# A change to a kernel

A Trainium2 kernel in Tile. Each change is traced through the code before it is run; then its result is given, and at the end why.

## The inputs

From the reference program:

~~~python
D_MODEL = 2048
BATCH = 1
SEQ = 256
DEPTH = 1
CHUNK = 64
NORM_EPS = 1e-6
RW_HEAD_DIM = 64
RW_WIDTH = D_MODEL // 2
RW_HEADS = RW_WIDTH // RW_HEAD_DIM
RW_DECAY_LORA = 96
RW_A_LORA = 96
RW_GATE_LORA = 256
RW_LN_EPS = 64e-5
RW_COLS = 3 * RW_WIDTH + RW_DECAY_LORA + RW_A_LORA + RW_GATE_LORA
RET_HEADS = 8
RET_QK_DIM = 128
RET_V_DIM = 256
RET_QK_WIDTH = RET_HEADS * RET_QK_DIM
RET_V_WIDTH = RET_HEADS * RET_V_DIM
RET_COLS = 2 * RET_QK_WIDTH + 2 * RET_V_WIDTH
ROPE_BASE = 10000.0
GATE_COLS = 2 * D_MODEL
IN_COLS = RW_COLS + RET_COLS + GATE_COLS
N_GROUPS = 4
EXPERTS_PER_GROUP = 8
N_EXPERTS = N_GROUPS * EXPERTS_PER_GROUP
TOP_K = 2
EXPERT_FF = 512
MOE_BLOCK = 128
kernel_name = 'hybrid_rwkv7_retention_hmoe_block'
~~~

The reference program's inputs, by name, type and shape:

~~~text
x: float32 [1, 256, 2048]
norm1_g: float32 [1, 2048]
w_in: float32 [1, 2048, 13760]
mu_shift: float32 [1, 3520]
rw_w0: float32 [1, 1024]
rw_w2: float32 [1, 96, 1024]
rw_a0: float32 [1, 1024]
rw_a2: float32 [1, 96, 1024]
rw_g2: float32 [1, 256, 1024]
rw_k_k: float32 [1, 1024]
rw_k_a: float32 [1, 1024]
rw_r_k: float32 [1, 1024]
rw_lnx_g: float32 [1, 1024]
rw_lnx_b: float32 [1, 1024]
ret_norm_g: float32 [1, 2048]
w_up_a: float32 [1, 1024, 2048]
w_up_b: float32 [1, 2048, 2048]
w_out: float32 [1, 2048, 2048]
norm2_g: float32 [1, 2048]
w_group: float32 [1, 2048, 4]
b_group: float32 [1, 4]
w_expert: float32 [1, 2048, 32]
b_expert: float32 [1, 32]
e_gate: float32 [1, 32, 2048, 512]
e_up: float32 [1, 32, 2048, 512]
e_down: float32 [1, 32, 512, 2048]
final_norm_g: float32 [2048]
~~~

## The kernel

This version passes the check below. Parts that the changes do not touch are left out, as marked.

~~~python
import math
import numpy as np
import concourse.bass as bass
import concourse.tile as tile
from concourse import mybir
F32 = mybir.dt.float32
F32R = mybir.dt.float32r
BF16 = mybir.dt.bfloat16
I32 = mybir.dt.int32
AF = mybir.ActivationFunctionType
ALU = mybir.AluOpType
AX = mybir.AxisListType
P = 128
D = 2048
T = 256
KT = D // P
# ... lines 17 to 21 left out
GATE0 = 3520 + 6144
LG = [math.log1p(-(2.0 ** (-5.0 - h))) for h in range(8)]
KSCALE = 128.0 ** -0.5
RING = 3
W2 = 13
W3 = 2
PIECES = ((0, 512), (512, 512), (1024, 512), (1536, 256), (1792, 256))
V_MU, V_W0, V_A0, V_KK, V_KA, V_RK, V_LG, V_LB, V_RN, V_G1, V_G2, V_G2K, V_EPS = (
    0, 28, 36, 44, 52, 60, 68, 76, 84, 100, 116, 132, 148)
NV = 152
class Pool:
    def __init__(self, tc, **kw):
        self.cm = tc.tile_pool(**kw)
        self.pool = self.cm.__enter__()
    def tile(self, *a, **k):
        return self.pool.tile(*a, **k)
    def close(self):
# ... lines 39 to 45 stand in the diff
    def mx(name):
        return ps.tile([P, 512], F32, tag="mx", name=name, bufs=2)
    def rx(name):
# ... lines 49 to 65 stand in the diff
    hl = [hp.tile([P, 4, T], F32R, name=f"hl{i}") for i in range(4)]
# ... lines 67 to 77 stand in the diff
                nc.scalar.activation(hh[i][:, k, :], xts[i][:, k, :], AF.Copy, scale=g1)
                nc.vector.scalar_tensor_tensor(hl[i][:, k, :], xts[i][:, k, :], g1, hh[i][:, k, :].bitcast(F32),
                                               op0=ALU.mult, op1=ALU.subtract)
        for k in range(4 * i, 4 * i + 4):
            sq = rw.tile([P, T], F32, tag="S", name=f"sq{k}", bufs=2) if k else acc
            nc.scalar.activation(sq, xts[i][:, k % 4, :], AF.Square)
            if k:
# ... lines 85 to 90 stand in the diff
        for tb in range(2):
            nc.tensor.matmul(ssp[:, T + 2 * tb:T + 2 * tb + 2], acc[:, tb * P:tb * P + P], ones[:, 0:2], start=True,
                             stop=True)
        nc.scalar.activation(rs, ssp[:, :T + 4], AF.Sqrt, scale=1.0 / D, bias=col(V_EPS))
# ... lines 95 to 100 stand in the diff
            wh = whl.tile([P, 1024], F32R, tag="wh", name=f"wh{cnt[0]}")
            wl = whl.tile([P, 1024], F32R, tag="wl", name=f"wl{cnt[0]}")
            cnt[0] += 1
            wh, wl = (t[:, :w.shape[1] * n].rearrange("p (k c) -> p k c", c=n) for t in (wh, wl))
            nc.scalar.activation(wh, w, AF.Copy)
            nc.vector.tensor_sub(wl, w, wh.bitcast(F32))
# ... lines 107 to 164 stand in the diff
        if min(rows) == P:
            nc.vector.tensor_mul(raw[:, :, 1:], pt, rsb)
            nc.vector.tensor_sub(out, raw[:, :, :T], raw[:, :, 1:])
        else:
            r = min(rows)
            nc.vector.tensor_mul(raw[:r, :, 1:], pt[:r], rsb[:r])
            nc.vector.tensor_sub(out[:r], raw[:r, :, :T], raw[:r, :, 1:])
        for c in range(2):
# ... lines 173 to 197 stand in the diff
    def v2(t):
        return t.rearrange("p (c t) -> p c t", t=T)
    def c4(t):
        return t.rearrange("p q (c t) -> p q c t", t=64)
    def rwkv_pre(z, r, k, v, H):
# ... lines 203 to 209 stand in the diff
        def vc(base, q):
            return col(base + 2 * z + q)
        pw, pa = v2(mx(f"pw{z}")), v2(mx(f"pa{z}"))
        for q in range(2):
# ... lines 214 to 221 stand in the diff
        for q in range(2):
# ... lines 223 to 229 stand in the diff
        for e in range(2):
            nc.vector.tensor_mul(H["pcm"][:, :, js, e], tP[:, :, :, 64].rearrange("p q c -> p c q"),
                                 bones[:, 64 * e:64 * e + 1].unsqueeze(1).to_broadcast([P, 4, 2]))
        kk, s2, nrm = tA, tB, tB
# ... lines 234 to 243 stand in the diff
                                       op1=ALU.mult)
        nc.vector.tensor_mul(ar[:, :, :, 64:], c4(r), tP[:, :, :, 1:])
        nc.vector.tensor_mul(kk, kk, tD)
        nc.vector.tensor_mul(bk[:, :, :, 0:64], c4(kk), c4(tC))
        kp = tD
        for q in range(2):
            nc.vector.tensor_scalar(kp[:, q, :], tD[:, q, :], -1.0, vc(V_KA, q), op0=ALU.add, op1=ALU.mult)
        nc.vector.scalar_tensor_tensor(kp, kp, 1.0, k, op0=ALU.add, op1=ALU.mult)
        nc.vector.tensor_mul(bk[:, :, :, 64:], c4(kp), c4(tC))
        rk = tB
# ... lines 254 to 260 stand in the diff
                for c in range(2):
                    for q in range(2):
                        nc.tensor.matmul(pg[:, c, q, :], bk[s, q, 2 * cc + c, :], ar[s, q, 2 * cc + c, :],
                                         start=True, stop=True)
# ... lines 265 to 284 stand in the diff
                 UV=rw.tile([P, 4, 8, 64], F32, tag="UV", name=f"UV{hf}"),
                 M=rw.tile([P, 4, 8, P], F32, tag="M", name=f"M{hf}"),
# ... lines 287 to 297 stand in the diff
                              M[o, :, :, o].rearrange("s c h t -> s (c h) t"))
        nc.sync.dma_start(At, scr[0])
        nc.gpsimd.memset(Tn, 0.0)
        nc.gpsimd.memset(Tn.rearrange("p a b -> p (a b)")[:, ::33], 1.0)
        for s in range(31):
            n, m = 31 - s, s + 1
            tmp = rw.tile([64, 272], F32, tag="tt", name=f"tt{hf}_{s}", bufs=1)
            tv = tmp[:, :n * m].rearrange("p (a b) -> p a b", b=m)
# ... lines 306 to 320 stand in the diff
            for u in range(16):
# ... lines 322 to 335 stand in the diff
            pz = mx(f"pz{hf}{c}")[:64].rearrange("p (h x) -> p h x", x=64)
            for j in range(4):
                if c:
                    nc.tensor.matmul(pz[:, 2 * j:2 * j + 2, :], ar[:, j, c, 0:64], S[:, j], start=True, stop=False,
                                     skip_group_check=True)
                for e in range(2):
                    h = 2 * j + e
# ... lines 343 to 352 stand in the diff
                    nc.tensor.matmul(pS[:, j], BK[:, j, c, :], UV[:, c, 2 * j:2 * j + 2, :], start=True, stop=True)
                Sn = rw.tile([P, 4, 2, 64], F32, tag="S", name=f"S{hf}{c}", bufs=2)
                pcb = pcm[:, c].unsqueeze(3).to_broadcast([P, 4, 2, 64])
                if c:
                    nc.vector.tensor_add(Sn, pS, S)
                    nc.vector.tensor_mul(Sn, Sn, pcb)
                else:
                    nc.vector.tensor_mul(Sn, pS, pcb)
            py = mx(f"pY{hf}{c}")[:, :T].rearrange("p (j t) -> p j t", t=64)
            for j in range(4):
                if c:
                    nc.tensor.matmul(py[:, j, :], S[:, j], ar[:, j, c, 64:], start=True, stop=False,
                                     skip_group_check=True)
                for e in range(2):
                    h, s = 2 * j + e, slice(64 * e, 64 * e + 64)
# ... lines 368 to 392 stand in the diff
                    nc.tensor.matmul(pgt[:, q, :], lg[:, kq, q * P:q * P + P], lo[:, 2 + kq, :], start=kq == 0,
                                     stop=kq == 1)
            nc.vector.tensor_mul(oa[z], ym, pgt)
    def rotate(pt, name):
        t = rt.tile([P, 2, T], F32, tag=name[0], name=f"r{name}", bufs=2)
        nc.vector.tensor_mul(t, pt, rsb)
        sw = rt.tile([P, 2, T], F32, tag="sw", name=f"sw{name}", bufs=1)
        nc.sync.dma_start(sw[0:64], t[64:])
        nc.sync.dma_start(sw[64:], t[0:64])
        nc.vector.tensor_mul(t, t, cossin[:, 0:1, :].to_broadcast([P, 2, T]))
        nc.vector.tensor_mul(sw, sw, cossin[:, 1:2, :].to_broadcast([P, 2, T]))
# ... lines 404 to 409 stand in the diff
            c0 = RET0 + 2048 + 1024 * hf + 512 * j
            pv = proj_tm(w_in[:, c0:c0 + 512], KT, hsrc, f"v{hf}{j}")
# ... lines 412 to 446 stand in the diff
                nc.vector.tensor_mul(g, pts[e], rsb)
                s = rt.tile([P, 2, T], F32, tag="s2", name=f"sg{h}", bufs=1)
                nc.scalar.activation(s, g, AF.Sigmoid)
                nc.vector.tensor_mul(s, g, s)
# ... lines 451 to 495 stand in the diff
            return th[:, kt % 2, :], tl[:, kt % 2, :]
        return f
    mh = {}
    for b in range(4):
        pa = proj_cm(I["w_up_a"][:, 512 * b:512 * b + 512], 8, pair_src(oah), CT4, f"ua{b}")
        for j in range(2):
            nc.vector.tensor_mul(gates["a", b, j], pa[j], gates["a", b, j])
        pb = proj_cm(I["w_up_b"][:, 512 * b:512 * b + 512], 16, pair_src(obh), CT4, f"ub{b}")
        for j in range(2):
            ga, gb = gates["a", b, j], gates["b", b, j]
            nc.vector.tensor_mul(gb, pb[j], gb)
            nc.vector.tensor_add(ga, ga, gb)
            th, tl = gtile(f"mh{b}{j}", F32R), gtile(f"ml{b}{j}", F32R)
            nc.scalar.activation(th, ga, AF.Copy)
# ... lines 510 to 515 stand in the diff
    logits = logits_of(tc, env, wr, gtile)
    nc.sync.dma_start(x1, I["x"].rearrange("(b p) c -> p b c", p=P))
    for i, (c0, n) in enumerate(PIECES):
        cs = slice(c0, c0 + n)
        pts = proj_tm(I["w_out"][:, cs], KT, pair_src(mh), f"wo{i}", n)
        for tb in range(2):
            nc.vector.tensor_add(x1[:, tb, cs], x1[:, tb, cs], pts[tb])
            nc.scalar.activation(pts[tb], x1[:, tb, cs], AF.Square, accum_out=sq[:, tb, i:i + 1])
        if not i:
            nc.scalar.activation(env["junk"], sq[:, 0, 0:1], AF.Sqrt)
        for kt in range(c0 // P, (c0 + n) // P, 2):
# ... lines 527 to 532 stand in the diff
def logits_of(tc, env, wr, gtile):
    nc = tc.nc
    ps, x1, vec, ident = env["ps"], env["x1"], env["vec"], env["ident"]
    pl = env["pl"] = [ps.tile([P, 512], F32, tag="mx", name=f"pl{tb}", bufs=2) for tb in range(2)]
    def block(kt):
        pts = [ps.tile([P, T], F32, tag="rx", name=f"pt{kt + k}", bufs=2) for k in range(2)]
        ht = gtile(f"ht{kt}")
        for k in range(2):
            for tb in range(2):
                nc.tensor.transpose(pts[k][:, tb * P:tb * P + P], x1[:, tb, (kt + k) * P:(kt + k + 1) * P], ident)
        for k in range(2):
            g = vec[:, V_G2K + kt + k:V_G2K + kt + k + 1]
            if k:
                nc.vector.tensor_scalar(ht[:, k, :], pts[k], g, None, op0=ALU.mult)
# ... lines 547 to 553 left out
def route(tc, env):
    nc = tc.nc
    mo, ps, x1, xh = env["mo"], env["ps"], env["x1"], env["h2n"]
    vec, iota, pl = env["vec"], env["iota"], env["pl"]
    def mx(name):
        return ps.tile([P, 512], F32, tag="mx", name=name, bufs=2)
    def sm(name, *shape):
        return mo.tile([P, *shape], F32, name=name)
    r2 = sm("r2", 2)
    nc.vector.tensor_reduce(r2, env["ss"], axis=AX.X, op=ALU.add)
    nc.scalar.activation(r2, r2, AF.Sqrt, scale=1.0 / D, bias=vec[:, V_EPS:V_EPS + 1])
    nc.vector.reciprocal(r2, r2)
    lg = sm("lg", 2, 36)
    for tb in range(2):
# ... lines 568 to 576 left out
        nc.vector.tensor_tensor(e, v, bc(m.unsqueeze(2), 2, n), op=ALU.is_equal)
# ... lines 578 to 580 left out
        nc.vector.tensor_tensor(e, e, bc(mn.unsqueeze(2), 2, n), op=ALU.is_equal)
# ... lines 582 to 589 left out
    before, same = (mo.tile([P, 2, 8, 8], F32, tag="hh", name=n, bufs=2) for n in ("before", "same"))
    ea, eb = bc(ei.unsqueeze(3), 2, 8, 8), bc(ei.unsqueeze(2), 2, 8, 8)
    nc.vector.tensor_tensor(before, eb, ea, op=ALU.is_gt)
    nc.vector.tensor_tensor(same, eb, ea, op=ALU.is_equal)
# ... lines 594 to 596 left out
    nc.vector.tensor_reduce(pos, before, axis=AX.X, op=ALU.add)
# ... lines 598 to 601 left out
    pr = mx("pr")[:, :2 * NE].rearrange("p (b e) -> p b e", e=NE)
# ... lines 603 to 605 left out
    rk = sm("rk", 2, NE)
    nc.vector.tensor_scalar(rk, mf, -1e4, 1e4, op0=ALU.mult, op1=ALU.add)
    nc.vector.tensor_add(rk, rk, pr)
    for i in range(4):
        ks = slice(4 * i, 4 * i + 4)
        for tb in range(2):
            nc.scalar.activation(xh[:, tb, ks, :], x1[:, tb].rearrange("p (c k) -> p k c", k=KT)[:, ks, :], AF.Copy,
                                 scale=r2[:, tb:tb + 1])
    def weights():
        gx, gw, w1, w2 = sm("gx", 2, 4), sm("gw", 2), sm("w1", 2), sm("w2", 2)
# ... lines 616 to 627 left out
        nc.vector.tensor_scalar(w1, w2, 1.0, None, op0=ALU.add)
# ... lines 629 to 637 left out
        for tb in range(2):
# ... lines 639 to 647 left out
def experts(tc, I, env, out, rk, wt, tagp, weights=None):
    nc = tc.nc
    mo, ps, x1, xh = env["mo"], env["ps"], env["x1"], env["h2n"]
    vec, ident, iota = env["vec"], env["ident"], env["iota"]
    res = None
# ... lines 653 to 658 left out
    def mx(name):
        return ps.tile([P, 512], F32, tag="mx", name=tagp + name, bufs=2)
    def rx(name):
        return ps.tile([P, 512], F32, tag="rx", name=tagp + name, bufs=2)
    def pj(name):
        return ps.tile([P, 512], F32, tag="pj", name=tagp + name, bufs=4)
# ... lines 665 to 669 left out
        pt = mx(f"ht{e}")[:, :P].rearrange("p (k s) -> p k s", s=SL)
# ... lines 671 to 679 left out
        pt = mx(f"dt{name}")[:, :T].rearrange("p (b t) -> p b t", t=P)
        for tb in range(2):
# ... lines 682 to 686 left out
    for g in range(NG):
        es = slice(4 * g, 4 * g + 4)
        last = g == NG - 1
        Dg = mo.tile([P, 2, 4, SL], F32, tag="Dg", name=f"{tagp}Dg{g}", bufs=2)
        for tb in range(2):
# ... lines 692 to 708 left out
        for e4 in range(4):
# ... lines 710 to 727 left out
            if not e4:
                if weights and not g:
                    res = weights()
# ... lines 731 to 746 left out
            for k in range(4):
                t = chunk(f"{tagp}d{e}_{k}")
                nc.sync.dma_start(t, wd[:, k, :].rearrange("p (a b) -> p a b", a=4))
                for j in range(4):
                    nc.tensor.matmul(pd[32 * j:32 * j + 32, :], hT[:, k, :], t[:, j, :], start=k == 0, stop=k == 3,
                                     skip_group_check=True)
            for j in range(4):
                dst, src = Y4[sl, 512 * j:512 * j + 512], pd[32 * j:32 * j + 32, :]
# ... lines 755 to 758 left out
            if e4 == 3 or (last and e4 == 1):
                n = SL * e4 + SL
                for tb in range(2):
                    for j in range(4):
                        cs = slice(512 * j, 512 * j + 512)
# ... lines 764 to 770 left out
    def down(i):
        c0, n = PIECES[i]
        pd = pj(f"pdL{i}")
        for q, (wd, hT) in enumerate(hL):
            t = chunk(f"{tagp}dL{i}{q}")
            nc.sync.dma_start(t[:, :, :n], wd[:, :, c0:c0 + n])
            for k in range(4):
                o = 64 * q + 32 * (k % 2)
                nc.tensor.matmul(pd[o:o + 32, :n], hT[:, k, :], t[:, k, :n], start=k < 2, stop=k > 1,
                                 skip_group_check=True)
        YL = mo.tile([P, 512], F32, tag="XE", name=f"{tagp}YL{i}", bufs=4)
# ... lines 782 to 784 left out
    for i, (c0, n) in enumerate(PIECES):
        YL, cs = nxt, slice(c0, c0 + n)
        if i + 1 < len(PIECES):
            nxt = down(i + 1)
        for tb in range(2):
# ... lines 790 to 793 left out
        for tb in range(2):
            nc.vector.tensor_mul(env["oo"][tb][:, cs], x1[:, tb, cs], env["fg"][:, cs])
    sf = mo.tile([P, 2], F32, name=f"{tagp}sf")
    nc.vector.tensor_reduce(sf, env["ss"], axis=AX.X, op=ALU.add)
    nc.scalar.activation(sf, sf, AF.Sqrt, scale=1.0 / D, bias=vec[:, V_EPS:V_EPS + 1])
    nc.vector.reciprocal(sf, sf)
    for tb in range(2):
        for h in range(2):
            cs = slice(1024 * h, 1024 * h + 1024)
            for i in range(2):
                oc = env["oo"][tb][:, 1024 * h + 512 * i:1024 * h + 512 * i + 512]
                if i:
                    nc.scalar.activation(oc, oc, AF.Copy, scale=sf[:, tb:tb + 1])
                else:
                    nc.vector.tensor_scalar(oc, oc, sf[:, tb:tb + 1], None, op0=ALU.mult)
            nc.sync.dma_start(out[tb * P:tb * P + P, cs], env["oo"][tb][:, cs])
    return res
# ... lines 811 to 825 stand in the diff
        env["x1"] = env["x1p"].tile([P, 2, D], F32, name="x1")
        env["w2"] = Pool(tc, name="w2", bufs=W2, side="left", reuse_waits="tile")
        for nm, shape in (("iota", [P, 40]), ("tri", [P, 8, 8]), ("b36", [P, 36])):
            env[nm] = env["x1p"].tile(shape, F32, name=nm)
            nc.sync.dma_start(env[nm], C[nm].to_broadcast(shape) if nm == "b36" else C[nm])
        env["lt"] = env["x1p"].tile([P, P], BF16, name="lt")
        nc.sync.dma_start(env["lt"], C["lt"])
        env["ones16"] = env["x1p"].tile([P, P], BF16, name="ones16")
        nc.vector.memset(env["ones16"], 1.0)
    env["open_moe"] = open_moe
    phase1(tc, I, C, env, dbg)
# ... lines 837 to 844 stand in the diff
    rounds = nc.values_load(nr[0:1, 0:1], min_val=0, max_val=7)
# ... lines 846 to 852 stand in the diff
    i = np.arange(P)
    c["ident"] = np.eye(P, dtype=np.float32)
    c["bones"] = np.kron(np.eye(2), np.ones((64, 64))).astype(np.float32)
    s = i[:, None] % 64
    t = i[None, :] % 64
    c["mask"] = np.where(i[None, :] < 64, s < t, s <= t).astype(np.float32)
    d0 = np.ones((P, T), np.float32)
    d0[:, ::64] = 0
    c["d0"] = d0
    half = np.float32(64)
    inv = np.float32(10000.0) ** (-np.arange(64, dtype=np.float32) / half)
    ang = (np.arange(T, dtype=np.float32)[None, :] * inv[:, None]).astype(np.float32)
# ... lines 865 to 871 stand in the diff
    return c
def pack(inputs):
    g = {k: np.asarray(v) for k, v in inputs.items()}
    def cols(a):
        return np.ascontiguousarray(a.reshape(-1, P).T)
    vec = np.zeros((P, NV), np.float32)
    mu = g["mu_shift"][0]
    vec[:, V_MU:V_MU + 24] = cols(mu[:3072])
# ... lines 880 to 882 left out
    for base, nm in ((V_W0, "rw_w0"), (V_A0, "rw_a0"), (V_KK, "rw_k_k"), (V_KA, "rw_k_a"), (V_RK, "rw_r_k"),
                     (V_LG, "rw_lnx_g"), (V_LB, "rw_lnx_b"), (V_RN, "ret_norm_g"), (V_G1, "norm1_g")):
        a = cols(g[nm][0])
        vec[:, base:base + a.shape[1]] = a
# ... lines 887 to 892 left out
    for nm in ("w_in", "rw_w2", "rw_a2", "rw_g2", "w_up_a", "w_up_b", "w_out"):
        A[nm] = np.ascontiguousarray(g[nm][0])
    for nm in ("e_gate", "e_up", "e_down"):
# ... lines 896 to 903 left out
def kernel(**inputs):
# ... lines 905 to 908 left out
    arrays, I, C = {}, {}, {}
    for src, dst, pre in ((A, I, "in_"), (Cc, C, "cst_")):
        for name, a in src.items():
            arrays[f"{pre}{name}_dram"] = a
            dst[name] = nc.dram_tensor(f"{pre}{name}_dram", a.shape, mybir.dt.from_np(a.dtype),
# ... lines 914 to 919 left out
~~~

## The check

Each version is built for the chip and then run in the instruction-level simulator with its race detector on. The run must end, and the outputs must be finite and agree with the reference within bounds. A version can fail by a data race, a semaphore race, a deadlock, NaN or inf, wrong values, a read of memory that it has not written, or a refusal by the build. The simulator fills memory that was never written with NaN and refuses most reads of bytes that still belong to an earlier tile. Tile gives a tile its slot at its first write; tiles of one tag take their slots in the order in which the code first writes them, while other ready work may be reordered; a deadlock over slots is found when the kernel is built.

## Change 1, to the kernel above

~~~diff
--- before.py
+++ after.py
@@ -39,7 +39,7 @@
         self.cm.__exit__(None, None, None)
 def phase1(tc, I, C, env, dbg):
     nc = tc.nc
-    cst, ring, ps = env["cst"], env["ring"], env["ps"]
+    cst, ps = env["cst"], env["ps"]
     vec, ident = env["vec"], env["ident"]
     def pj(name):
         return ps.tile([P, 512], F32, tag="pj", name=name, bufs=4)
@@ -49,17 +49,26 @@
         return ps.tile([P, 512], F32, tag="rx", name=name, bufs=2)
     def col(i):
         return vec[:, i:i + 1]
-    whl = Pool(tc, name="whl", bufs=2, side="right")
+    ring = Pool(tc, name="ring", bufs=5, side="right")
+    whl = Pool(tc, name="whl", bufs=3, side="right")
     op = Pool(tc, name="o", bufs=1, side="left")
     hp = Pool(tc, name="h", bufs=1, side="left")
     rt = Pool(tc, name="ret", bufs=1, side="left")
+    rl = Pool(tc, name="rl", bufs=1, side="left")
     rw = Pool(tc, name="rw", bufs=1, side="right")
-    bones, ones = rt.tile([P, P], F32, name="bones"), rt.tile([P, P], F32, name="ones")
-    nc.vector.memset(ones, 1.0)
+    bonr, oner = rt.tile([P, P], F32R, name="bonr"), rt.tile([P, P], F32R, name="oner")
+    bones, ones = bonr.bitcast(F32), oner.bitcast(F32)
+    def parts(src, pool, tag, name):
+        s = pool.tile([P, 2, src.shape[1]], F32R, tag=tag, name=f"{name}s")
+        nc.scalar.activation(s[:, 0], src, AF.Copy)
+        nc.vector.tensor_sub(s[:, 1], src, s[:, 0].bitcast(F32))
+        return s
+    def colsum(dst, w, s):
+        for i in range(2):
+            nc.tensor.matmul(dst, w, s[:, i], start=not i, stop=i == 1)
     mask = rw.tile([P, P], F32, name="mask")
     d0 = rw.tile([P, T], F32, name="d0")
     cossin = rt.tile([P, 2, 256], F32, name="cossin")
-    dist = rt.tile([P, 256], F32, name="dist")
     xt = rw.tile([P, KT, T], F32, tag="M", name="xt")
     xts = [xt[:, 4 * i:4 * i + 4, :] for i in range(4)]
     hh = [hp.tile([P, 4, T], F32R, name=f"hh{i}") for i in range(4)]
@@ -67,11 +76,11 @@
     acc = rw.tile([P, T], F32, tag="tt", name="acc")
     xq = [0]
     def load_x():
-        i = xq[0]
-        if i == 4:
+        i, odd = divmod(xq[0], 2)
+        xq[0] += 1
+        if odd or i > 3:
             return
-        xq[0] += 1
-        with tc.high_priority(6000):
+        with tc.high_priority(3000):
             nc.sync.dma_start(xts[i], I["xT"][:, 4 * i:4 * i + 4, :])
             for k in range(4):
                 g1 = col(V_G1 + 4 * i + k)
@@ -85,6 +94,9 @@
                 nc.vector.tensor_add(acc, acc, sq)
     rs = hp.tile([P, T + 4], F32, name="rs")
     rsb = rs[:, :T].unsqueeze(1).to_broadcast([P, 2, T])
+    one = rw.tile([P, P], F32, tag="raw", name="one")
+    nc.vector.memset(one, 1.0)
+    nc.vector.tensor_copy(oner, one)
     def x_stats():
         ssp = mx("ssp")
         nc.tensor.matmul(ssp[:, :T], ones, acc, start=True, stop=True)
@@ -95,6 +107,23 @@
         nc.vector.reciprocal(rs, rs)
     def hsrc(k):
         return hh[k // 4][:, k % 4, :], hl[k // 4][:, k % 4, :]
+    clock, chains = [0.0], []
+    def start(gen):
+        chains.append([gen, clock[0]])
+        return chains[-1]
+    def step(c):
+        try:
+            c[1] = max(c[1], clock[0]) + next(c[0])
+        except StopIteration:
+            chains.remove(c)
+    def tick(us):
+        clock[0] += us
+        for c in list(chains):
+            while c in chains and c[1] <= clock[0]:
+                step(c)
+    def finish(c):
+        while c in chains:
+            step(c)
     cnt = [0]
     def split(w, n):
         with tc.high_priority(3000):
@@ -107,58 +136,55 @@
         return wh, wl
     def load(src, k0, n, name, nmax=512):
         load_x()
-        w = ring.tile([P, 4, 512], F32, tag="w", name=name)
+        w = ring.tile([P, 1024], F32, tag="w", name=name)
+        w = w.rearrange("p (k c) -> p k c", c=nmax)[:, :, :n]
         with tc.high_priority(3000):
-            w = w.rearrange("p a b -> p (a b)").rearrange("p (k c) -> p k c", c=nmax)[:, :, :n]
-            ks = 2048 // nmax
-            step = ks // 2 if xq[0] == 1 else ks
-            for k in range(0, ks, step):
-                nc.sync.dma_start(w[:, k:k + step, :],
-                                  src.rearrange("(k p) c -> p k c", p=P)[:, k0 + k:k0 + k + step, :])
-        return w
+            nc.sync.dma_start(w, src.rearrange("(k p) c -> p k c", p=P)[:, k0:k0 + 1024 // nmax, :])
+        return split(w, n)
     def proj_cm(src, nkt, rhs, cts, name):
         n = max(o + w for o, w in cts)
         pts = [pj(f"{name}p{i}") for i in range((len(cts) + 1) // 2)]
-        for q in range(nkt // 4):
-            w = load(src, 4 * q, n, f"{name}w{q}")
-            for u in range(2):
-                wh, wl = split(w[:, 2 * u:2 * u + 2, :n], n)
-                for pi, pt in enumerate(pts):
-                    for k in range(2):
-                        kt = 4 * q + 2 * u + k
-                        xh, xl = rhs(kt)
-                        for c in range(2):
-                            o, cw = cts[2 * pi + c]
-                            dst = pt[:cw, c * T:(c + 1) * T]
-                            last = kt == nkt - 1
-                            nc.tensor.matmul(dst, wh[:, k, o:o + cw], xh, start=kt == 0 and c == 0, stop=False,
-                                             skip_group_check=True)
-                            nc.tensor.matmul(dst, wh[:, k, o:o + cw], xl, start=False, stop=False,
-                                             skip_group_check=True)
-                            nc.tensor.matmul(dst, wl[:, k, o:o + cw], xh, start=False, stop=last,
-                                             skip_group_check=True)
+        for q in range(nkt // 2):
+            wh, wl = load(src, 2 * q, n, f"{name}w{q}")
+            for pi, pt in enumerate(pts):
+                for k in range(2):
+                    kt = 2 * q + k
+                    xh, xl = rhs(kt)
+                    for c in range(2):
+                        o, cw = cts[2 * pi + c]
+                        dst = pt[:cw, c * T:(c + 1) * T]
+                        last = kt == nkt - 1
+                        nc.tensor.matmul(dst, wh[:, k, o:o + cw], xh, start=kt == 0 and c == 0, stop=False,
+                                         skip_group_check=True)
+                        nc.tensor.matmul(dst, wh[:, k, o:o + cw], xl, start=False, stop=False,
+                                         skip_group_check=True)
+                        nc.tensor.matmul(dst, wl[:, k, o:o + cw], xh, start=False, stop=last,
+                                         skip_group_check=True)
+                tick(1.28)
         return [p.rearrange("p (c t) -> p c t", t=T) for p in pts]
     def proj_tm(src, nkt, lhs, name, n=512):
         pts = [pj(f"{name}t{i}")[:, :n] for i in range(2)]
-        per = 2048 // n
+        per = 1024 // n
         for q in range(nkt // per):
-            w = load(src, per * q, n, f"{name}w{q}", n)
-            for u in range(2):
-                h = per // 2
-                wh, wl = split(w[:, h * u:h * u + h, :], n)
-                for tb in range(2):
-                    for k in range(h):
-                        kt = per * q + h * u + k
-                        xh, xl = lhs(kt)
-                        ts = slice(tb * P, tb * P + P)
-                        nc.tensor.matmul(pts[tb], xh[:, ts], wh[:, k, :], start=kt == 0, stop=False)
-                        nc.tensor.matmul(pts[tb], xl[:, ts], wh[:, k, :], start=False, stop=False)
-                        nc.tensor.matmul(pts[tb], xh[:, ts], wl[:, k, :], start=False, stop=kt == nkt - 1)
+            wh, wl = load(src, per * q, n, f"{name}w{q}", n)
+            for tb in range(2):
+                for k in range(per):
+                    kt = per * q + k
+                    xh, xl = lhs(kt)
+                    ts = slice(tb * P, tb * P + P)
+                    nc.tensor.matmul(pts[tb], xh[:, ts], wh[:, k, :], start=kt == 0, stop=False)
+                    nc.tensor.matmul(pts[tb], xl[:, ts], wh[:, k, :], start=False, stop=False)
+                    nc.tensor.matmul(pts[tb], xh[:, ts], wl[:, k, :], start=False, stop=kt == nkt - 1)
+                tick(1.28)
         return pts
     CT4 = [(0, 128), (128, 128), (256, 128), (384, 128)]
     w_in = I["w_in"]
     def pblock(c0, name):
         return proj_cm(w_in[:, c0:c0 + 512], KT, hsrc, CT4, name)
+    def recip(t):
+        for q in range(t.shape[1]):
+            for c in range(0, t.shape[2], P):
+                nc.vector.reciprocal(t[:, q, c:c + P], t[:, q, c:c + P])
     def shifted(pt, out, mu, rows, name):
         raw = rw.tile([P, 2, T + 1], F32, tag="raw", name=f"raw{name}", bufs=1)
         nc.gpsimd.memset(raw[:, :, 0:1], 0.0)
@@ -173,25 +199,29 @@
             r = rows[c]
             nc.vector.scalar_tensor_tensor(out[:r, c, :], out[:r, c, :], vec[:r, mu + c:mu + c + 1],
                                            raw[:r, c, 1:], op0=ALU.mult, op1=ALU.add)
-    lo = rw.tile([P, 4, T], F32, name="lo")
+    lo = rl.tile([P, 4, T], F32, name="lo")
     pts = proj_cm(w_in[:, 3072:3520], KT, hsrc, [(0, 96), (96, 96), (192, 128), (320, 128)], "lora")
     x_stats()
-    for t, src in ((mask, "mask"), (d0, "d0"), (cossin, "cossin"), (dist, "dist"), (ident, "ident"),
-                   (bones, "bones")):
+    bon = rw.tile([P, P], F32, tag="S", name="bon", bufs=2)
+    for t, src in ((mask, "mask"), (d0, "d0"), (cossin, "cossin"), (ident, "ident"),
+                   (bon, "bones")):
         nc.sync.dma_start(t, C[src])
+    nc.vector.tensor_copy(bonr, bon)
     shifted(pts[0], lo[:, 0:2, :], V_MU + 24, (96, 96), "la")
     shifted(pts[1], lo[:, 2:4, :], V_MU + 26, (P, P), "lb")
     nc.scalar.activation(lo[:96, 0, :], lo[:96, 0, :], AF.Tanh)
     nc.scalar.activation(lo[:, 2:4, :], lo[:, 2:4, :], AF.Sigmoid)
-    oa = [op.tile([P, 2, T], F32, name=f"oa{z}") for z in range(4)]
-    ob = [op.tile([P, 2, T], F32, name=f"ob{z}") for z in range(8)]
-    def rkv(hf):
+    oab = [op.tile([P, 2, T], F32, tag="o", name=f"o{z}", bufs=12) for z in range(12)]
+    oa, ob = oab[:4], oab[4:]
+    def rkv(hf, before=None):
         res = {}
         for i, nm in enumerate("rkv"):
             pts = pblock(i * 1024 + hf * 512, f"{nm}{hf}")
+            if nm == "v" and before:
+                finish(before)
             for j in range(2):
                 z = 2 * hf + j
-                t = rw.tile([P, 2, T], F32, tag=nm, name=f"{nm}s{z}", bufs=2)
+                t = (rl if nm == "v" else rw).tile([P, 2, T], F32, tag=nm, name=f"{nm}s{z}", bufs=2)
                 shifted(pts[j], t, V_MU + 8 * i + 2 * z, (P, P), f"{nm}{z}")
                 res[nm, z] = t
         return res
@@ -203,7 +233,7 @@
         js = slice(2 * (z % 2), 2 * (z % 2) + 2)
         hs = slice(4 * (z % 2), 4 * (z % 2) + 4)
         bk, ar, UV, M = H["bk"][:, js], H["ar"][:, js], H["UV"][:, :, hs], H["M"][:, :, hs]
-        lw = rw.tile([96, 2, 256], F32, tag="lw", name=f"lw{z}")
+        lw = rw.tile([P, 2, 256], F32, tag="lw", name=f"lw{z}")[:96]
         cs = slice(256 * z, 256 * z + 256)
         nc.sync.dma_start(lw[:, 0, :], I["rw_w2"][:, cs])
         nc.sync.dma_start(lw[:, 1, :], I["rw_a2"][:, cs])
@@ -214,8 +244,14 @@
             nc.tensor.matmul(pw[:, q, :], lw[:, 0, q * P:q * P + P], lo[:96, 0, :], start=True, stop=True)
         for q in range(2):
             nc.tensor.matmul(pa[:, q, :], lw[:, 1, q * P:q * P + P], lo[:96, 1, :], start=True, stop=True)
-        AB = rw.tile([P, 2, 2, T], F32, tag="AB", name=f"AB{z}")
-        CD = rw.tile([P, 2, 2, T], F32, tag="CD", name=f"CD{z}")
+        for q in range(2):
+            pv = mx(f"pv{z}{q}").rearrange("p (c x) -> p c x", x=P)
+            for c in range(4):
+                nc.tensor.matmul(pv[64:, c, :], v[:, q, 64 * c:64 * c + 64], ident, start=True, stop=True)
+            nc.scalar.activation(UV[64:, :, 2 * q:2 * q + 2, :],
+                                 pv[64:].rearrange("p c (e x) -> p c e x", e=2), AF.Copy)
+        AB = rl.tile([P, 2, 2, T], F32, tag="AB", name=f"AB{z}")
+        CD = rl.tile([P, 2, 2, T], F32, tag="CD", name=f"CD{z}")
         tA, tB, tC, tD = AB[:, 0], AB[:, 1], CD[:, 0], CD[:, 1]
         for q in range(2):
             nc.scalar.activation(tA[:, q, :], pw[:, q, :], AF.Sigmoid, bias=vc(V_W0, q))
@@ -223,7 +259,7 @@
             nc.scalar.activation(tD[:, q, :], pa[:, q, :], AF.Sigmoid, bias=vc(V_A0, q))
         for q in range(2):
             nc.vector.tensor_tensor_scan(tB[:, q, :], d0, tA[:, q, :], 0.0, op0=ALU.mult, op1=ALU.add)
-        tP = rw.tile([P, 2, 4, 65], F32, tag="tP", name=f"P_{z}")
+        tP = rw.tile([P, 2, 4, 65], F32, tag="raw", name=f"P_{z}")
         nc.gpsimd.memset(tP[:, :, :, 0:1], 1.0)
         nc.scalar.activation(tP[:, :, :, 1:], c4(tB), AF.Exp, scale=-EM05)
         nc.scalar.activation(tC, tB, AF.Exp, scale=EM05)
@@ -234,10 +270,12 @@
         for q in range(2):
             nc.vector.tensor_scalar(kk[:, q, :], k[:, q, :], vc(V_KK, q), None, op0=ALU.mult)
         nc.scalar.activation(s2, kk, AF.Square)
+        st = parts(s2.rearrange("p q t -> p (q t)"), rl, "TN", f"pn{z}")
+        yield 9
         pn = mx(f"pn{z}")
-        nc.tensor.matmul(pn, bones, s2.rearrange("p q t -> p (q t)"), start=True, stop=True)
+        colsum(pn, bonr, st)
         nc.vector.tensor_scalar(nrm, v2(pn), 1e-24, None, op0=ALU.max)
-        nc.vector.reciprocal(nrm, nrm)
+        recip(nrm)
         nc.scalar.activation(nrm, nrm, AF.Sqrt)
         nc.vector.tensor_mul(kk, kk, nrm)
         nc.vector.scalar_tensor_tensor(ar[:, :, :, 0:64], c4(kk), -1.0, tP[:, :, :, 0:64], op0=ALU.mult,
@@ -254,7 +292,11 @@
         for q in range(2):
             nc.vector.scalar_tensor_tensor(rk[:, q, :], r[:, q, :], vc(V_RK, q), kp[:, q, :], op0=ALU.mult,
                                            op1=ALU.mult)
+        st = parts(rk.rearrange("p q t -> p (q t)"), rl, "TN", f"pb{z}")
+        yield 17
         for cc in range(2):
+            if cc:
+                yield 2
             for e in range(2):
                 pg = mx(f"pg{z}{cc}{e}").rearrange("p (c q x) -> p c q x", c=2, q=2)
                 s = slice(64 * e, 64 * e + 64)
@@ -265,20 +307,16 @@
                 for c in range(2):
                     nc.vector.tensor_mul(M[:, 2 * cc + c, e::2, :], pg[:, c],
                                          mask.unsqueeze(1).to_broadcast([P, 2, P]))
-        for q in range(2):
-            pv = mx(f"pv{z}{q}").rearrange("p (c x) -> p c x", x=P)
-            for c in range(4):
-                nc.tensor.matmul(pv[64:, c, :], v[:, q, 64 * c:64 * c + 64], ident, start=True, stop=True)
-            nc.scalar.activation(UV[64:, :, 2 * q:2 * q + 2, :],
-                                 pv[64:].rearrange("p c (e x) -> p c e x", e=2), AF.Copy)
+        yield 1
         pb = mx(f"pb{z}")
-        nc.tensor.matmul(pb, bones, rk.rearrange("p q t -> p (q t)"), start=True, stop=True)
+        colsum(pb, bonr, st)
         nc.vector.tensor_mul(v, v2(pb), v)
         for q in range(2):
             pk = mx(f"pk{z}{q}").rearrange("p (c x) -> p c x", c=4)
             for c in range(4):
                 nc.tensor.transpose(pk[:, c, :], bk[:, q, c, :], ident)
             nc.scalar.activation(bk[:, q], pk, AF.Copy)
+        yield 1
     def rwkv_half(hf, a):
         H = dict(bk=rw.tile([P, 4, 4, P], F32, tag="bk", name=f"bk{hf}"),
                  ar=rw.tile([P, 4, 4, P], F32, tag="ar", name=f"ar{hf}"),
@@ -287,11 +325,11 @@
                  pcm=rw.tile([P, 4, 4, 2], F32, tag="pcm", name=f"pcm{hf}"))
         nc.gpsimd.memset(H["UV"][0:64], 0.0)
         for z in (2 * hf, 2 * hf + 1):
-            rwkv_pre(z, a["r", z], a["k", z], a["v", z], H)
+            yield from rwkv_pre(z, a["r", z], a["k", z], a["v", z], H)
         BK, ar, UV, M, pcm = H["bk"], H["ar"], H["UV"], H["M"], H["pcm"]
         scr = env["dram"].tile([3, 64, 32, 32], F32, tag="scr", name=f"scr{hf}")
-        At = rw.tile([64, 32, 32], F32, tag="AB", name=f"At{hf}")
-        Tn = rw.tile([64, 32, 32], F32, tag="CD", name=f"Tn{hf}")
+        At = rl.tile([64, 32, 32], F32, tag="AB", name=f"At{hf}")
+        Tn = rl.tile([64, 32, 32], F32, tag="CD", name=f"Tn{hf}")
         for sb in range(2):
             o = slice(32 * sb, 32 * sb + 32)
             nc.sync.dma_start(scr[0, 32 * sb:32 * sb + 32].rearrange("u s t -> s u t"),
@@ -306,15 +344,17 @@
             nc.vector.tensor_mul(tv, At[:, s, s + 1:].unsqueeze(2).to_broadcast([64, n, m]),
                                  Tn[:, s, :m].unsqueeze(1).to_broadcast([64, n, m]))
             nc.vector.tensor_add(Tn[:, s + 1:, :m], Tn[:, s + 1:, :m], tv)
+            yield 1.3
         nc.sync.dma_start(scr[2], Tn)
         nc.vector.tensor_copy(At, Tn.rearrange("u t s -> u s t"))
         nc.sync.dma_start(scr[1], At)
-        TN = rw.tile([P, 32, 32], F32, tag="TN", name=f"TN{hf}")
+        TN = rl.tile([P, 32, 32], F32, tag="TN", name=f"TN{hf}")
         nc.sync.dma_start(TN[0:32], scr[2, 0:32].rearrange("u t s -> t u s"))
         for sb in range(2):
             o = slice(32 * sb, 32 * sb + 32)
             nc.sync.dma_start(M[o, :, :, o].rearrange("s c h t -> s (c h) t"),
                               scr[1, 32 * sb:32 * sb + 32].rearrange("u s t -> s u t"))
+        yield 11
         for cc in range(2):
             us = slice(16 * cc, 16 * cc + 16)
             px = mx(f"px{hf}{cc}").rearrange("p (u s) -> p u s", s=32)
@@ -322,14 +362,16 @@
                 nc.tensor.matmul(px[32:64, u, :], M[0:32, 2 * cc + u // 8, u % 8, 32:64], TN[0:32, 16 * cc + u, :],
                                  start=True, stop=True)
             nc.vector.tensor_copy(TN[32:64, us], px[32:64])
+            yield 1.2
             px2 = mx(f"py{hf}{cc}").rearrange("p (u s) -> p u s", s=32)
             for u in range(16):
                 nc.tensor.matmul(px2[0:32, u, :], TN[32:64, 16 * cc + u, :],
                                  M[32:64, 2 * cc + u // 8, u % 8, 32:64], start=True, stop=True)
             nc.vector.tensor_copy(M[0:32, 2 * cc:2 * cc + 2, :, 32:64],
                                   px2[0:32].rearrange("p (c h) s -> p c h s", c=2))
-        yT = rw.tile([P, 4, T], F32, tag="AB", name=f"yT{hf}")
-        ZN = rw.tile([P, 2, 512], F32, tag="CD", name=f"ZN{hf}")
+            yield 1.2
+        yT = rl.tile([P, 4, T], F32, tag="AB", name=f"yT{hf}")
+        ZN = rl.tile([P, 2, 512], F32, tag="CD", name=f"ZN{hf}")
         Z = ZN[0:64, 0].rearrange("p (h x) -> p h x", x=64)
         S = None
         for c in range(4):
@@ -343,10 +385,12 @@
                     nc.tensor.matmul(pz[:, h, :], M[:, c, h, 0:64], UV[:, c, h, :], start=not c, stop=True,
                                      skip_group_check=True)
             nc.vector.tensor_copy(Z, pz)
+            yield 1.2
             pu = mx(f"pu{hf}{c}")[:64].rearrange("p (h x) -> p h x", x=64)
             for h in range(8):
                 nc.tensor.matmul(pu[:, h, :], M[0:64, c, h, 0:64], Z[:, h, :], start=True, stop=True)
             nc.vector.tensor_copy(UV[0:64, c], pu)
+            yield 1.2
             if c < 3:
                 pS = mx(f"pS{hf}{c}").rearrange("p (j e x) -> p j e x", j=4, x=64)
                 for j in range(4):
@@ -368,25 +412,31 @@
                     nc.tensor.matmul(py[s, j, :], UV[:, c, h, :], M[:, c, h, 64:], start=not c, stop=True,
                                      skip_group_check=True)
             nc.scalar.activation(yT[:, :, 64 * c:64 * c + 64], py, AF.Copy)
+            yield 1.2
             if c < 3:
                 S = Sn
         for z in (2 * hf, 2 * hf + 1):
-            lg = rw.tile([P, 2, 256], F32, tag="lg", name=f"lg{z}")
+            lg = rw.tile([P, 2, 256], F32, tag="lw", name=f"lg{z}")
             nc.sync.dma_start(lg, I["rw_g2"][:, 256 * z:256 * z + 256].rearrange("(k p) c -> p k c", p=P))
             ym, sd = yT[:, 2 * (z % 2):2 * (z % 2) + 2, :], v2(ZN[:, 1])
+            st = parts(ym.rearrange("p q t -> p (q t)"), rl, "TN", f"pm{z}")
+            yield 2.5
             pm = mx(f"pm{z}")
-            nc.tensor.matmul(pm, bones, ym.rearrange("p q t -> p (q t)"), start=True, stop=True)
+            colsum(pm, bonr, st)
             nc.vector.scalar_tensor_tensor(ym, v2(pm), -1.0 / 64, ym, op0=ALU.mult, op1=ALU.add)
             nc.scalar.activation(sd, ym, AF.Square)
+            st = parts(sd.rearrange("p q t -> p (q t)"), rl, "TN", f"pq{z}")
+            yield 4
             pq = mx(f"pq{z}")
-            nc.tensor.matmul(pq, bones, sd.rearrange("p q t -> p (q t)"), start=True, stop=True)
+            colsum(pq, bonr, st)
             nc.scalar.activation(sd, v2(pq), AF.Sqrt, scale=1.0 / 64, bias=col(V_EPS + 1))
-            nc.vector.reciprocal(sd, sd)
+            recip(sd)
             nc.vector.tensor_mul(ym, ym, sd)
             for q in range(2):
                 nc.vector.tensor_scalar(ym[:, q, :], ym[:, q, :], col(V_LG + 2 * z + q), col(V_LB + 2 * z + q),
                                         op0=ALU.mult, op1=ALU.add)
             nc.vector.tensor_add(ym, ym, a["v", z])
+            yield 9
             pgt = v2(mx(f"pgt{z}"))
             for q in range(2):
                 for kq in range(2):
@@ -404,6 +454,7 @@
         nc.vector.tensor_add(t, t, sw)
         return t
     def ret_qkv(hf):
+        heads = []
         qs = [rotate(p, f"q{hf}{j}") for j, p in enumerate(pblock(RET0 + 512 * hf, f"q{hf}"))]
         ks = [rotate(p, f"k{hf}{j}") for j, p in enumerate(pblock(RET0 + 1024 + 512 * hf, f"k{hf}"))]
         for j in range(2):
@@ -412,35 +463,43 @@
             vt = rt.tile([P, 2, 512], F32, tag="v", name=f"vt{hf}{j}", bufs=2)
             for tb in range(2):
                 nc.scalar.activation(vt[:, tb, :], pv[tb], AF.Copy, scale=rs[:, T + 2 * tb:T + 2 * tb + 1])
-            for e in range(2):
-                h = 4 * hf + 2 * j + e
-                Dm = rt.tile([P, T], F32, tag="sd", name=f"Dm{h}", bufs=1)
-                nc.scalar.activation(Dm, dist, AF.Exp, scale=LG[h])
-                q, k = qs[j][:, e, :], ks[j][:, e, :]
-                pS = rx(f"ps{h}")
-                nc.tensor.matmul(pS[:, 0:256], k[:, 0:P], q, start=True, stop=True)
-                nc.tensor.matmul(pS[:, 256:384], k[:, P:], q[:, P:], start=True, stop=True)
-                sc = rt.tile([P, 384], F32, tag="sc", name=f"sc{h}", bufs=1)
-                nc.vector.scalar_tensor_tensor(sc[:, 0:256], pS[:, 0:256], KSCALE, Dm, op0=ALU.mult, op1=ALU.mult)
-                nc.vector.scalar_tensor_tensor(sc[:, 256:], pS[:, 256:384], KSCALE, Dm[:, 0:P], op0=ALU.mult,
-                                               op1=ALU.mult)
-                po = rx(f"po{h}").rearrange("p (e t) -> p e t", t=T)
-                for et in range(2):
-                    cs = slice(e * 256 + et * P, e * 256 + et * P + P)
-                    nc.tensor.matmul(po[:, et, :], vt[:, 0, cs], sc[:, 0:256], start=True, stop=False)
-                    nc.tensor.matmul(po[:, et, P:], vt[:, 1, cs], sc[:, 256:], start=False, stop=True)
-                s2 = rt.tile([P, 2, T], F32, tag="s2", name=f"s2{h}", bufs=1)
-                nc.scalar.activation(s2, po, AF.Square)
-                pm = rx(f"pm{h}")
-                for et in range(2):
-                    nc.tensor.matmul(pm[:, :T], ones, s2[:, et, :], start=et == 0, stop=et == 1)
-                sd = rt.tile([P, T], F32, tag="sd", name=f"sd{h}", bufs=1)
-                nc.scalar.activation(sd, pm[:, :T], AF.Sqrt, scale=1.0 / 256, bias=col(V_EPS))
-                nc.vector.reciprocal(sd, sd)
-                nc.vector.tensor_mul(ob[h], po, sd.unsqueeze(1).to_broadcast([P, 2, T]))
-    def ret_g(hf):
+            heads.append(start(ret_heads(hf, j, qs[j], ks[j], vt)))
+        return heads
+    def ret_heads(hf, j, qt, kt, vt):
+        for e in range(2):
+            h = 4 * hf + 2 * j + e
+            Dm = rt.tile([P, T], F32, tag="Dm", name=f"Dm{h}")
+            nc.sync.dma_start(Dm, C["decay"][h])
+            yield 1.3
+            q, k = qt[:, e, :], kt[:, e, :]
+            pS = rx(f"ps{h}")
+            nc.tensor.matmul(pS[:, 0:256], k[:, 0:P], q, start=True, stop=True)
+            nc.tensor.matmul(pS[:, 256:384], k[:, P:], q[:, P:], start=True, stop=True)
+            sc = rt.tile([P, 384], F32, tag="sc", name=f"sc{h}", bufs=1)
+            nc.vector.tensor_mul(sc[:, 0:256], pS[:, 0:256], Dm)
+            nc.vector.tensor_mul(sc[:, 256:], pS[:, 256:384], Dm[:, 0:P])
+            yield 2
+            po = rx(f"po{h}").rearrange("p (e t) -> p e t", t=T)
+            for et in range(2):
+                cs = slice(e * 256 + et * P, e * 256 + et * P + P)
+                nc.tensor.matmul(po[:, et, :], vt[:, 0, cs], sc[:, 0:256], start=True, stop=False)
+                nc.tensor.matmul(po[:, et, P:], vt[:, 1, cs], sc[:, 256:], start=False, stop=True)
+            s2 = rt.tile([P, 2, T], F32, tag="s2", name=f"s2{h}", bufs=1)
+            nc.scalar.activation(s2, po, AF.Square)
+            nc.vector.tensor_add(s2[:, 0, :], s2[:, 0, :], s2[:, 1, :])
+            st = parts(s2[:, 0, :], rt, "sw", f"pr{h}")
+            yield 4
+            pm = rx(f"pm{h}")
+            colsum(pm[:, :T], oner, st)
+            sd = rt.tile([P, T], F32, tag="sd", name=f"sd{h}", bufs=1)
+            nc.scalar.activation(sd, pm[:, :T], AF.Sqrt, scale=1.0 / 256, bias=col(V_EPS))
+            recip(sd.unsqueeze(1))
+            nc.vector.tensor_mul(ob[h], po, sd.unsqueeze(1).to_broadcast([P, 2, T]))
+            yield 2
+    def ret_g(hf, heads):
         for j in range(2):
             pts = pblock(RET0 + 4096 + 1024 * hf + 512 * j, f"g{hf}{j}")
+            finish(heads[j])
             for e in range(2):
                 h = 4 * hf + 2 * j + e
                 g = rt.tile([P, 2, T], F32, tag="sw", name=f"gg{h}", bufs=1)
@@ -451,45 +510,44 @@
                 for et in range(2):
                     nc.vector.scalar_tensor_tensor(ob[h][:, et, :], ob[h][:, et, :], col(V_RN + 2 * h + et),
                                                    s[:, et, :], op0=ALU.mult, op1=ALU.mult)
-    rwkv_half(0, rkv(0))
-    ret_qkv(0)
-    ret_g(0)
-    rwkv_half(1, rkv(1))
-    ret_qkv(1)
-    ret_g(1)
+    chain = None
+    for hf in range(2):
+        chain = start(rwkv_half(hf, rkv(hf, chain)))
+        ret_g(hf, ret_qkv(hf))
+    gates = {}
+    def gate(b, mk):
+        for i, nm in enumerate("ab"):
+            pts = pblock(GATE0 + 2048 * i + 512 * b, f"gate{nm}{b}")
+            for j in range(2):
+                g = mk(f"g{nm}{b}{j}", nm)
+                nc.vector.tensor_mul(g, pts[j], rsb)
+                nc.scalar.activation(g, g, AF.Sigmoid)
+                gates[nm, b, j] = g
+    gate(0, lambda name, nm: rt.tile([P, 2, T], F32, tag="qk"["ab".index(nm)], name=name, bufs=2))
+    finish(chain)
     rw.close()
+    rl.close()
+    if dbg:
+        for z in range(4):
+            nc.sync.dma_start(dbg["oa"][:, 2 * z:2 * z + 2, :], oa[z])
+        for z in range(8):
+            nc.sync.dma_start(dbg["ob"][:, 2 * z:2 * z + 2, :], ob[z])
     gt = Pool(tc, name="gt", bufs=1, side="right", reuse_waits="tile")
     wr = gt.tile([P, KT, 36], F32, name="wr")
     nc.sync.dma_start(wr, C["wr"])
     def gtile(name, dt=F32):
         return gt.tile([P, 2, T], dt, tag="g", name=name, bufs=18)
-    gates = {}
-    for b in range(4):
-        for i, nm in enumerate("ab"):
-            pts = pblock(GATE0 + 2048 * i + 512 * b, f"gate{nm}{b}")
-            for j in range(2):
-                g = gtile(f"g{nm}{b}{j}")
-                nc.vector.tensor_mul(g, pts[j], rsb)
-                nc.scalar.activation(g, g, AF.Sigmoid)
-                gates[nm, b, j] = g
-    rt.close()
-    hp.close()
-    osp = Pool(tc, name="os", bufs=1, side="left", reuse_waits="tile")
-    def split_act(src, name, pool, mk):
-        res = []
-        for i, s in enumerate(src):
-            th, tl = mk(f"{name}h{i}"), mk(f"{name}l{i}")
-            nc.scalar.activation(th, s, AF.Copy)
-            nc.vector.tensor_sub(tl, s, th.bitcast(F32))
-            res.append((th, tl))
-        return res
-    oah = split_act(oa, "oas", osp, lambda n: osp.tile([P, 2, T], F32R, name=n))
-    obh = split_act(ob, "obs", osp, lambda n: osp.tile([P, 2, T], F32R, name=n))
-    if dbg:
-        for z in range(4):
-            nc.sync.dma_start(dbg["oa"][:, 2 * z:2 * z + 2, :], oa[z])
-        for z in range(8):
-            nc.sync.dma_start(dbg["ob"][:, 2 * z:2 * z + 2, :], ob[z])
+    osp = Pool(tc, name="os", bufs=1, side="right", reuse_waits="tile")
+    osr = []
+    for i, f in enumerate(oab):
+        th = osp.tile([P, 2, T], F32R, name=f"oh{i}")
+        tl = (op if i else osp).tile([P, 2, T], F32R, tag="o", name=f"ol{i}", bufs=12 if i else 1)
+        nc.scalar.activation(th, f, AF.Copy)
+        nc.vector.tensor_sub(tl, f, th.bitcast(F32))
+        osr.append((th, tl))
+    oah, obh = osr[:4], osr[4:]
+    for b in range(1, 4):
+        gate(b, lambda name, nm: gtile(name))
     def pair_src(lst):
         def f(kt):
             th, tl = lst[kt // 2]
@@ -510,6 +568,8 @@
             nc.vector.tensor_sub(tl, ga, th.bitcast(F32))
             mh[2 * b + j] = (th, tl)
     osp.close()
+    rt.close()
+    hp.close()
     op.close()
     env["open_moe"]()
     x1, sq = env["x1"], env["ss"]
@@ -527,6 +587,7 @@
             logits(kt)
     gt.close()
     whl.close()
+    ring.close()
 NE = 32
 SL = 32
 NG = 8
@@ -811,15 +872,16 @@
 def body(tc, I, C, out, dbg=None):
     nc = tc.nc
     cst = Pool(tc, name="cst", bufs=1, side="left")
-    ring = Pool(tc, name="ring", bufs=RING, side="left")
     ps = Pool(tc, name="ps", bufs=1, space=bass.MemoryType.PSUM)
     dram = Pool(tc, name="dram", bufs=2, space=bass.MemoryType.DRAM)
-    env = dict(cst=cst, ring=ring, ps=ps, dram=dram)
+    env = dict(cst=cst, ps=ps, dram=dram)
     for nm, shape in (("vec", [P, NV]), ("ident", [P, P])):
         env[nm] = cst.tile(shape, F32, name=nm)
     with tc.high_priority(7000):
         nc.sync.dma_start(env["vec"], C["vec"])
     env["ss"] = cst.tile([P, 2, 5], F32, name="ss")
+    nc.vector.memset(env["ss"], 0.0)
+    nc.scalar.activation(env["ss"], env["ss"], AF.Copy)
     env["junk"] = cst.tile([P, 1], F32, name="junk")
     def open_moe():
         env["x1p"] = Pool(tc, name="x1p", bufs=1, side="left", reuse_waits="tile")
@@ -837,8 +899,9 @@
     x1 = env["x1"]
     if dbg and "x1" in dbg:
         nc.sync.dma_start(dbg["x1"].rearrange("(b p) c -> p b c", p=P), x1)
+    env["ring"] = Pool(tc, name="fin", bufs=RING, side="right", reuse_waits="tile")
+    env["w3"] = Pool(tc, name="w3", bufs=W3, side="right", reuse_waits="tile")
     mo = env["mo"] = Pool(tc, name="mo", bufs=1, side="right", reuse_waits="tile")
-    env["w3"] = Pool(tc, name="w3", bufs=W3, side="right", reuse_waits="tile")
     env["h2n"] = mo.tile([P, 2, KT, P], F32, name="h2n")
     rk, wt, weights = route(tc, env)
     nr = experts(tc, I, env, out, rk, wt, "", weights)
@@ -846,7 +909,7 @@
     with tc.For_i(0, rounds):
         nc.vector.tensor_scalar(rk, rk, -float(SL), None, op0=ALU.add)
         experts(tc, I, env, out, rk, wt, "m")
-    for p in (env["w3"], mo, env["w2"], env["x1p"], dram, ps, ring, cst):
+    for p in (mo, env["w3"], env["ring"], env["w2"], env["x1p"], dram, ps, cst):
         p.close()
 def consts():
     c = {}
@@ -865,7 +928,8 @@
     cs, sn = np.cos(ang), np.sin(ang)
     c["cossin"] = np.stack([np.concatenate([cs, cs]), np.concatenate([-sn, sn])], axis=1).astype(np.float32)
     j, ii = np.arange(P)[:, None], np.arange(T)[None, :]
-    c["dist"] = np.where(j // 64 <= ii // 64, np.abs(ii - j), 1e6).astype(np.float32)
+    dist = np.where(j // 64 <= ii // 64, np.abs(ii - j), np.inf)
+    c["decay"] = np.stack([KSCALE * np.exp(dist * lg) for lg in LG]).astype(np.float32)
     c["iota"] = np.tile(np.concatenate([np.arange(32), 32 * np.arange(1, 8), [0]]), (P, 1)).astype(np.float32)
     c["lt"] = (i[:, None] < i[None, :]).astype(mybir.dt.np(BF16))
     c["tri"] = np.tile((i[None, :8] < i[:8, None]).astype(np.float32), (P, 1, 1))
~~~

### Trace

1. Hunks in order.
 - `ring` becomes a phase-1 pool, 5 slots of [P,1024], right side. `whl` goes to 3 slots. New pool `rl` is on the left.
 - `bones`/`ones` become F32 views of F32R tiles `bonr`/`oner`. `parts` and `colsum` replace fp32 group sums. `dist` is gone.
 - `load_x` loads on every second call. `clock`, `start`, `step`, `tick`, `finish` drive generators.
 - `load` moves 1024 columns and splits at once. `proj_cm`/`proj_tm` are re-looped. `recip` works in pieces.
 - `bon` takes tag "S", `tP` and `one` take "raw", `lg` takes "lw", `parts` takes "TN" or "sw". `v`, `lo`, AB, CD and TN live in `rl`. `oab` has tag "o", 12 slots.
 - `rwkv_pre`, `rwkv_half` and `ret_heads` yield. `C["decay"]` replaces the `dist` exponential.
 - `gate(0)` uses rt tags "q"/"k". The `tl` tiles reuse tag "o". Pool closing order changes. "fin", `w3` and `mo` are on the right. `ss` is zeroed.

2. Pool stacks. Left opens cst, op, hp, rt, rl; right opens ring, whl, rw. `rw.close()` and `rl.close()` each take the top. Right then adds gt, osp. `osp.close()`, then `rt`, `hp`, `op` on the left; x1p and w2 open over cst; `gt`, `whl`, `ring` close last. The final loop closes mo, w3, ring, w2, x1p. Every close takes the top of its side.

3. Space in phase 1, bytes per partition.
 - cst 608+512+64+32 = 1216. op 12×2048 = 24576. hp 8×4096+1056 = 33824.
 - rt: 512+512+2048, q and k 8192, sw 2048, v 8192, Dm 1024, sc 1536, s2 2048, sd 1024 = 27136.
 - rl: lo 4096, v 4096, AB, CD, TN 12288 = 20480. Left total 107232.
 - ring 20480, whl 24576.
 - rw: mask 512, d0 1024, M 16384, S 4096, tt 1088, raw 2080, r and k 8192, lw 2048, bk, ar, UV 24576, pcm 128 = 60128. Right total 105184.
 - Sum 212416. The Trainium skill's SBUF page gives about 208 KiB usable on trn2, which is 212992. It fits by a few hundred bytes, a thin margin resting on that rounded figure.

4. Space at w_out: cst 1216, x1p 16384+160+256+160+256+256 = 17472, w2 13×8192 = 106496 if its chunks are [P,4,512], as the expert views suggest; ring and whl 45056; gt 2304+36864 = 39168. Sum 209408, inside by about 3,400. In the middle phase: left 86752, right 45056+39168+26624, total 197600. The expert phase keeps the same sizes, with the ring's 3 slots now on the right side.

5. Does `load_x` fill x before it is read? Calls 0, 2, 4, 6 load blocks 0 to 3. Projection trip q reads kt 2q and 2q+1. Trip 0 needs block 0, trip 2 (kt 4, 5) block 1, trip 6 (kt 12) block 3. Each is loaded in the same trip, and `x_stats` follows all eight. Closed by `i, odd = divmod(xq[0], 2)`.

6. Shapes in `load`: nmax 512 gives two k-blocks; the lora width 448 gives [P,2,448], and `split` views 2×448 of 1024. For n=256, `per`=4 and 1024/256=4. `range(nkt // 2)` covers 16 and 8; start at kt 0 and stop at kt 15 or 7 stay right. PSUM remains pj 4, mx 2, rx 2 = 8 banks.

7. Are the new operands written and legal? `oner` is copied from `one` before `x_stats`; `bonr` from `bon` after its load. `s[:, 0]` is written by ScalarE as F32R, `s[:, 1]` by VectorE, as `wh`/`wl` already are. `colsum` pairs F32R with F32R into fp32 of 512 or 256 columns, within a bank. Ones are exact, and the hi/lo pair keeps the value to well below fp32r rounding. The sum of two squares before `parts` replaces the two-matmul accumulation.

8. `decay`: KSCALE·exp(dist·lg); inf times a negative `lg` is -inf, whose exp is 0. The score multiplies drop KSCALE to match, and Dm[:, 0:P] still serves the second diagonal block.

9. Timing of chain 0. A yield of 1.3 needs two ticks (2.56); one of 1.2 needs one. Each pre takes about 33, the solve 31×2.56=79, then 11.5, 5, 15 and 36: about 214. Before `finish(before)`, retention gives six blocks of 20.48 (123) and rkv(1) three (61), so about 184. The chain is thus unfinished at v, and `finish` emits the rest before any new v tile is made. Is the v slot safe? The old `v` is read by `nc.vector.tensor_add(ym, ym, a["v", z])`, now emitted first. r and k of half 1 are written near 143 and 164; half 0's pre ended near 67, so their slots and "raw" (tP) are free.

10. Tag "TN": pn's pair is read by colsum before pb's pair is made; pb's pair lives over yields in which nothing makes another TN tile; TN itself ends before pm's pair. "lw" and "S" likewise run in chain order. `pv` now precedes `v = pb*v`, so UV still gets the raw v.

11. Can two head chains lock rx (2 slots)? `po` is held over `yield 4` until `ob[h]`, and pm needs the other slot. If j=1's po were emitted before j=0's pm, both slots would be held and pm would wait for ever. Chain j=0 starts at v1's tick 0 and steps at ticks 1, 3, 5, 9, 11, 13, 15, 19, 21. v1 has 16 ticks, so j=1 starts then and steps at 17, 19, 21. At tick 19, j=0 is first in the list: pm1, then ps2; po2 comes at 21. The rx order is ps1, po1, pm1, ps2, po2, and no two po's are open together. Dm, sc, s2 and sd follow the same order.

12. The "sw" tag in `ret_g`: j=1 makes `st` for its second head at tick 31, read at 35. The g0 block ends at tick 32, and `gg` then asks for the single sw slot. Does `gg` wait on something that waits on it? The releasing colsum needs only `st` and an rx slot. The three ticks of g1 matmuls before it use the two other pj slots, and their split work does not read `gg`. A priority scheduler may place those first; no data or slot edge leads from colsum back to `gg`. Closed, with a delay only.

13. `gate(0)` takes q and k slots after both heads finished. For tag "o", tl1 waits for oab[0], whose last reads make th0 and tl0 in `osp`; each later tl_i waits for oab[i-1]. No cycle, since i=0 goes elsewhere. gt's 18 slots: 12 gates, and 4 mh tiles after b=0 make 16; at b=1, 18 at most; each pair frees two.

14. The lines of `experts` that pick from `env["ring"]` are left out. "fin" carries that name with the old 3 slots and is opened before `experts`.

15. Weighing: no certain fault was found. The riskiest new access is the second head chain's use of rx while `po` is held; it is closed by the tick order of step 11, with pm1 emitted ahead of po2. The remaining risks are the few hundred spare bytes and the scheduler's treatment of slots waiting across chains. The forecast is a pass; the likeliest failure otherwise is a slot deadlock or lack of space.

Verdict before the run: it passes the check (chance of passing: 77 in 100).

### Result

The version passed the check.

## Why change 1 passed

A near version deadlocked:

~~~text
DeadlockException: Deadlock detected!
Tile rawr3_3219 (needed by I-3220, InstMemset from kernel.py::190) is waiting for a slot of tag 'raw' of pool 'rw' (bufs=1); all of that tag's slots are held by rawr2_3212.
Tile pr2s_2432 (needed by I-2433, InstActivation from kernel.py::63) is waiting for a slot of tag 'sw' of pool 'ret' (bufs=1); all of that tag's slots are held by pr1s_2357.
Tile pm1_2476 (needed by I-2477, InstMatmult from kernel.py::68) is waiting for a slot of tag 'rx' of pool 'ps' (bufs=2); all of that tag's slots are held by po1_2349, po2_2424.
[cut]
~~~

From that version to this one:

~~~diff
--- before.py
+++ after.py
@@ -161,5 +161,5 @@
                         nc.tensor.matmul(dst, wl[:, k, o:o + cw], xh, start=False, stop=last,
                                          skip_group_check=True)
-                tick(0.95)
+                tick(1.28)
         return [p.rearrange("p (c t) -> p c t", t=T) for p in pts]
     def proj_tm(src, nkt, lhs, name, n=512):
@@ -176,5 +176,5 @@
                     nc.tensor.matmul(pts[tb], xl[:, ts], wh[:, k, :], start=False, stop=False)
                     nc.tensor.matmul(pts[tb], xh[:, ts], wl[:, k, :], start=False, stop=kt == nkt - 1)
-                tick(0.95)
+                tick(1.28)
         return pts
     CT4 = [(0, 128), (128, 128), (256, 128), (384, 128)]
@@ -212,7 +212,6 @@
     nc.scalar.activation(lo[:96, 0, :], lo[:96, 0, :], AF.Tanh)
     nc.scalar.activation(lo[:, 2:4, :], lo[:, 2:4, :], AF.Sigmoid)
-    oar = [op.tile([P, 2, T], F32R, name=f"oa{z}") for z in range(4)]
-    obr = [op.tile([P, 2, T], F32R, name=f"ob{z}") for z in range(8)]
-    oa, ob = [t.bitcast(F32) for t in oar], [t.bitcast(F32) for t in obr]
+    oab = [op.tile([P, 2, T], F32, tag="o", name=f"o{z}", bufs=12) for z in range(12)]
+    oa, ob = oab[:4], oab[4:]
     def rkv(hf, before=None):
         res = {}
@@ -540,13 +539,12 @@
         return gt.tile([P, 2, T], dt, tag="g", name=name, bufs=18)
     osp = Pool(tc, name="os", bufs=1, side="right", reuse_waits="tile")
-    def split_o(src, name):
-        res = []
-        for i, t in enumerate(src):
-            th, f = osp.tile([P, 2, T], F32R, name=f"{name}{i}"), t.bitcast(F32)
-            nc.scalar.activation(th, f, AF.Copy)
-            nc.vector.tensor_sub(t, f, th.bitcast(F32))
-            res.append((th, t))
-        return res
-    oah, obh = split_o(oar, "oas"), split_o(obr, "obs")
+    osr = []
+    for i, f in enumerate(oab):
+        th = osp.tile([P, 2, T], F32R, name=f"oh{i}")
+        tl = (op if i else osp).tile([P, 2, T], F32R, tag="o", name=f"ol{i}", bufs=12 if i else 1)
+        nc.scalar.activation(th, f, AF.Copy)
+        nc.vector.tensor_sub(tl, f, th.bitcast(F32))
+        osr.append((th, tl))
+    oah, obh = osr[:4], osr[4:]
     for b in range(1, 4):
         gate(b, lambda name, nm: gtile(name))
~~~

The weakest place is tag "rx", with two slots. A head's `po` is read again by `nc.vector.tensor_mul(ob[h], po, ...)`, which follows `pm` in the same generator segment, after `yield 4`. If another head's `po` is emitted in that gap, both slots stay held and `pm` can never get one.

`tick(1.28)` sets the emission order. Counted from the start of the j=0 chain, po1 falls at tick 15 and pm1 at 19. The j=1 chain starts after 16 ticks and emits ps2 at 19, behind pm1 in list order, and po2 at 21. So pm1 comes first and po1 is released.

At `tick(0.95)` the same count gives po1 at tick 19, ps2 at 19, po2 at 22 and pm1 only at 24. That is the message: pm1 waits for "rx", "held by po1_2349, po2_2424". pr2s waits for pr1s on "sw" for the same reason: the second head's `parts` was emitted before the first head's `colsum`. rawr3 waiting on rawr2 is likely a knock-on.

The deciding rule, stated with the check, is that tiles of one tag are first written in code order; the message shows the result. Here ticks change code order. The deadlock was found at build, so no program reached a chip.

The trace in hindsight. Step 11 decided it: its ticks 1, 3, 5, 9, 11, 13, 15, 19, 21 and 17, 19, 21 recount correctly, and the near version's message shows the very order it ruled out. The sums recount too: 212416 bytes with a few hundred spare, 209408, 197600, and about 214 against 184 in step 9. The pass settles the space doubt of step 3 and the scheduling doubt of step 12 for the build and simulator. Step 4 rested on unseen chunk shapes, and its "keeps the same sizes" for the expert phase was a guess; step 14 rested on left-out lines.

To carry over. When generators interleaved by a simulated clock share a small slot tag, count the ticks at which each chain emits its tiles, and check that no second chain's held tile lands between the first chain's held tile and the tile needed to release it.
